# A change to a kernel

A Trainium2 kernel in raw Bass. Each change is traced through the code before it is run; then its result is given, and at the end why.

## The inputs

From the reference program:

~~~python
D_MODEL = 2048
BATCH = 1
SEQ = 256
DEPTH = 1
DEC_BATCH = 8
DEC_SEQ = 1
PAST_LEN = 1024
PAGE_SIZE = 128
N_HEADS = 8
HEAD_DIM = 64
V_DIM = 2 * HEAD_DIM
ATTN_QK = N_HEADS * 2 * HEAD_DIM
ATTN_WIDTH = N_HEADS * V_DIM
D_CONV = 1024
CONV_WIDTH = 3
D_FF = 5632
ROPE_THETA = 500000.0
ROT_DIM = HEAD_DIM // 4
Q_BLOCK = 128
LN_EPS = 1e-5
NEG_INF = -1e30
DEEPNORM_ALPHA = (2.0 * DEPTH) ** 0.25
DEEPNORM_BETA = (8.0 * DEPTH) ** -0.25
SPLIT_SIZES = (ATTN_QK, ATTN_QK, ATTN_WIDTH, D_CONV, D_CONV, D_CONV, D_MODEL, D_MODEL)
SPLIT_OFFSETS = [int(o) for o in np.cumsum(SPLIT_SIZES)[:-1]]
D_IN = int(sum(SPLIT_SIZES))
kernel_name = 'hybrid_diffattn_shortconv_macaron_deepnorm_step'
_drawn_inputs = setup_inputs
def setup_inputs(seed: int = 0) -> dict:
    key = jax.random.key(seed)
    ks = jax.random.split(key, 24)
    n_pages = PAST_LEN // PAGE_SIZE
    n_used = DEC_BATCH * n_pages
    n_pool = n_used + (n_used + 3) // 4
    def nrm(k, shape, scale):
        return jax.random.normal(k, shape, jnp.float32) * scale
    return {
        'x_prompt': nrm(ks[0], (BATCH, SEQ, D_MODEL), 1.0),
        'x_sample': nrm(ks[1], (DEC_BATCH, DEC_SEQ, D_MODEL), 1.0),
        'cache_k': nrm(ks[2], (DEPTH, n_pool, PAGE_SIZE, N_HEADS, V_DIM), 1.0),
        'cache_v': nrm(ks[3], (DEPTH, n_pool, PAGE_SIZE, N_HEADS, V_DIM), 1.0),
        'state_conv': nrm(ks[4], (DEPTH, DEC_BATCH, CONV_WIDTH - 1, D_CONV), 1.0),
        'page_table': jax.random.permutation(ks[5], n_pool)[:n_used].reshape(DEC_BATCH, n_pages).astype(jnp.int32),
        'ln_g': 1.0 + nrm(ks[6], (DEPTH, 3, D_MODEL), 0.02),
        'ln_b': nrm(ks[7], (DEPTH, 3, D_MODEL), 0.02),
        'ffn1_w_gate': nrm(ks[8], (DEPTH, D_MODEL, D_FF), D_MODEL ** -0.5),
        'ffn1_w_up': nrm(ks[9], (DEPTH, D_MODEL, D_FF), D_MODEL ** -0.5),
        'ffn1_w_down': nrm(ks[10], (DEPTH, D_FF, D_MODEL), D_FF ** -0.5 * DEEPNORM_BETA),
        'w_in': nrm(ks[11], (DEPTH, D_MODEL, D_IN), D_MODEL ** -0.5),
        'conv_w': nrm(ks[12], (DEPTH, CONV_WIDTH, D_CONV), CONV_WIDTH ** -0.5),
        'lambda_q1': nrm(ks[13], (DEPTH, HEAD_DIM), 0.1),
        'lambda_k1': nrm(ks[14], (DEPTH, HEAD_DIM), 0.1),
        'lambda_q2': nrm(ks[15], (DEPTH, HEAD_DIM), 0.1),
        'lambda_k2': nrm(ks[16], (DEPTH, HEAD_DIM), 0.1),
        'subln_g': 1.0 + nrm(ks[17], (DEPTH, V_DIM), 0.02),
        'w_attn_out': nrm(ks[18], (DEPTH, ATTN_WIDTH, D_MODEL), ATTN_WIDTH ** -0.5 * DEEPNORM_BETA),
        'w_conv_out': nrm(ks[19], (DEPTH, D_CONV, D_MODEL), D_CONV ** -0.5 * DEEPNORM_BETA),
        'w_o': nrm(ks[20], (DEPTH, D_MODEL, D_MODEL), D_MODEL ** -0.5 * DEEPNORM_BETA),
        'ffn2_w_gate': nrm(ks[21], (DEPTH, D_MODEL, D_FF), D_MODEL ** -0.5),
        'ffn2_w_up': nrm(ks[22], (DEPTH, D_MODEL, D_FF), D_MODEL ** -0.5),
        'ffn2_w_down': nrm(ks[23], (DEPTH, D_FF, D_MODEL), D_FF ** -0.5 * DEEPNORM_BETA),
    }
def setup_inputs(seed=0):
    import zlib
    import numpy as np
    out = dict(_drawn_inputs(seed))
    spreads = {}
    factors = {'lambda_q1': 7.841, 'lambda_k1': 8.0, 'lambda_q2': 7.725, 'lambda_k2': 8.0, 'subln_g': 8.0}
    for name, (base, spread) in spreads.items():
        noise = np.random.default_rng([zlib.crc32(name.encode()), seed]).standard_normal(out[name].shape)
        drawn = base * np.exp(spread * noise) if base else spread * noise
        out[name] = __import__('jax').numpy.asarray(drawn.astype(out[name].dtype))
    for name, factor in factors.items():
        out[name] = (out[name] * factor).astype(out[name].dtype)
    return out
~~~

## The kernel

This version passes the check below. Parts that the changes do not touch are left out, as marked.

~~~python
from contextlib import ExitStack, contextmanager
import numpy as np
import concourse.bass as bass
from concourse import mybir
ALU = mybir.AluOpType
ACT = mybir.ActivationFunctionType
F32 = mybir.dt.float32
F32R = mybir.dt.float32r
I32 = mybir.dt.int32
AX = mybir.AxisListType.X
P = 128
D = 2048
T = 256
B = 8
N = T + B
F = 5632
HEADS, HD, VD = 8, 64, 128
DC = 1024
PAGE, PAGES = 128, 8
DT, FT, AT = D // P, F // P, DC // P
KC, MC = 2, 4
RING = 4
LEAD = 3
WC = MC * P
ALPHA = 2.0 ** 0.25
LN_EPS = 1e-5
NORMS = 3
LAMBDA_INIT = 0.8 - 0.6
SCALE = HD ** -0.5
NEG = -1e30
ROT = 8
SLOTS = PAGES + 1
PT = 2
QUARTERS = 4
class Count:
    def __init__(self, n=0):
        self.n, self.term = n, 0
    def __call__(self, ahead=0):
        return self.term + (self.n + ahead)
    def add(self, by=1):
        self.n += by
        return self()
@contextmanager
def loop(eng, times, *steps):
    with eng.Fori(0, times) as i:
        starts = [c.n for c, _ in steps]
        for c, s in steps:
            c.term = i * s
        yield i
        for (c, s), n in zip(steps, starts):
            assert c.n == n + s, (c.n, n, s)
    for (c, s), n in zip(steps, starts):
        c.term, c.n = 0, n + times * s
class Progress:
    def __init__(self):
        self.split = Count()
        self.landed = [Count() for _ in range(RING)]
        self.tiles = Count()
        self.chunks = Count(RING)
        self.out = [Count(MC), Count(MC)]
    def steps(self, chunks):
        return ((self.split, 2 * chunks), *((slot, 16 * 2 * chunks // RING) for slot in self.landed),
                (self.tiles, 2 * (MC - 1)), (self.chunks, 2 * chunks), (self.out[0], MC), (self.out[1], MC))
    def skip_panel(self, banks, chunks):
        self.tiles.add(MC - 1)
        self.chunks.add(chunks)
        self.out[banks].add(MC)
def program(nc, a, out):
    with ExitStack() as ctx:
        def sem(name):
            return ctx.enter_context(nc.semaphore(name))
        top = nc.sbuf_base
        end = nc.sbuf_usable_end
        def at(name, shape, dt=F32, offset=None):
            nonlocal top
            size = int(np.prod(shape[1:])) * 4
            if offset is None:
                top = -(-top // 32) * 32
                offset, top = top, top + size
            assert offset + size <= end, (name, offset, size, end)
            return nc.alloc_sbuf_tensor_at(name, shape, dt, offset=offset)
        TILE = N * 4
        x_at = (top + 31) // 32 * 32
        x_hi = at("x_hi", [P, DT, N], F32R)
        x_lo = at("x_lo", [P, DT, N], F32R)
        y = at("y", [P, DT, N], F32, x_at)
        y_norm = at("y_norm", [P, DT, N], F32, x_at + DT * TILE)
# ... lines 88 to 93 left out
        ln_g = at("ln_g", [P, 3, DT])
        ln_b = at("ln_b", [P, 3, DT])
# ... lines 96 to 108 left out
        mean = at("mean", [P, N])
        mean_sq = at("mean_sq", [P, N])
        rstd = at("rstd", [P, N])
        eps = at("eps", [P, 2])
        warm = at("warm", [P, 1])
# ... lines 114 to 167 left out
        ps = ctx.enter_context(nc.psum_tensor("ps", [P, 8, 512], F32))
# ... lines 169 to 171 left out
        xs_in = sem("xs_in")
        made = sem("made")
        w_landed = [sem(f"w_landed{i}") for i in range(RING)]
        w_hi_ready = sem("w_hi_ready")
        w_lo_ready = sem("w_lo_ready")
        w_used = sem("w_used")
        tile_done = sem("tile_done")
        out_of = [sem("out_of_banks0"), sem("out_of_banks1")]
        x_hi_ready = sem("x_hi_ready")
        x_ready = sem("x_ready")
        h_hi_ready = sem("h_hi_ready")
        h_ready = sem("h_ready")
        dve_step = sem("dve_step")
        lam_prod_ready = sem("lam_prod_ready")
        lam_sum = sem("lam_sum")
        lam_exp = sem("lam_exp")
        ln_first = sem("ln_first")
        ln_first_sum = sem("ln_first_sum")
        ln_shifted = sem("ln_shifted")
        ln_squared = sem("ln_squared")
        ln_partial = sem("ln_partial")
        ln_sums = sem("ln_sums")
        ln_var = sem("ln_var")
        ln_std = sem("ln_std")
        ln_scaled = sem("ln_scaled")
        ln_out = sem("ln_out")
        turned = sem("turned")
        tok_ready = sem("tok_ready")
# ... lines 200 to 250 left out
        q_scratch = nc.dram_tensor("q_scratch", [B, DC], F32, kind="Internal").ap()
        block = ctx.enter_context(nc.Block())
        K_CH, H_CH, A_CH = DT // KC, FT // KC, AT // KC
        FFN_PAIRS = F // WC
        OUT_PAIRS = D // WC // 2
        C_PAIRS = 3 * DC // (2 * WC)
        G_PAIRS = 2 * D // (2 * WC)
        CONSTS, MADE = 16 * 7, 8
        NORM_AFTER = 3, 5
        V_TURN, K_BACK, FIRST_HEAD, HEAD_CH = 1, 5, 7, 5
        VALUE_PANELS = [K_CH, K_CH, A_CH, A_CH]
        PAGES_AFTER = {K_CH: (3, 3, 2, 2, 2, 2, 2, 0), A_CH: (6, 5, 5, 0)}
        TURN_EVEN = {K_CH: 3, A_CH: 2}
        def through_page(chunks, k):
            c = next(c for c in range(chunks) if sum(PAGES_AFTER[chunks][:c + 1]) >= k)
            return c + 1 + k
        def sums_bank(b):
            return 4 * (1 - b // 2 % 2) + (2 if b % 2 == 0 else 0)
        HEAD_NORM = 3
        def at_head(h):
            return FIRST_HEAD + HEAD_CH * h
# ... lines 272 to 274 left out
        def _(sp):
            n = Count()
            pages = Count()
            def chunk(w, k0, col):
                sp.wait_ge(w_lo_ready, n.add())
                s = (n.n - 1) % RING
                src = w[k0 * P:(k0 + KC) * P, bass.ds(col, WC)].rearrange("(k p) n -> p k n", p=P)
                sp.dma_start(w_raw[:, s], src).then_inc(w_landed[s], 16)
            def ffn(gate, up, down):
                with loop(sp, FFN_PAIRS, (n, 2 * K_CH)) as i:
                    for w in (gate, up):
                        for c in range(K_CH):
                            chunk(w, KC * c, i * WC)
                out_proj(down, H_CH)
            def out_pair(w, chunks, i, part=slice(None)):
                for p, c in [(p, c) for p in range(2) for c in range(chunks)][part]:
                    chunk(w, KC * c, i * (2 * WC) + p * WC)
            def out_proj(w, chunks):
                with loop(sp, OUT_PAIRS, (n, 2 * chunks)) as i:
                    out_pair(w, chunks, i)
            def page_numbers(seq):
                return nc.values_load_multi_w_load_instructions(
                    page_ids[0:1, bass.ds(seq * PAGES, PAGES)], engines=[mybir.EngineType.SP],
                    min_val=0, max_val=a["cache_k"].shape[1] - 1)[1]
            def page(cache, p, dst):
                return sp.dma_start(dst, cache[0, bass.ds(p, 1)].rearrange("a k h e -> (a k) (h e)"))
            def w_in_panel(i, p, after=None):
                for c in range(K_CH):
                    chunk(a["w_in"][0], KC * c, i * (2 * WC) + p * WC)
                    if after is not None:
                        after(c)
            def k_page(seq_ids, j, slot, free):
                sp.wait_ge(k_free, free)
                page(a["cache_k"], seq_ids[j], k_slots[slot]).then_inc(k_landed[slot], 16)
            def w_in_pair(i, seq):
                ids = page_numbers(seq)
                for p in range(2):
                    def keys(c):
                        if c % 2 == 1:
                            j = (p * K_CH + c) // 2
                            k_page(ids, j, j % 2, pages.add())
                    w_in_panel(i, p, keys)
# ... lines 317 to 323 left out
            def keys(c):
                if c == 0:
                    return
                for j in (c - 1,) if c < 2 * K_CH - 1 else (c - 1, c):
                    if j % PAGES == 0:
                        seq_ids[:] = page_numbers(j // PAGES)
                    pages.add()
                    k_page(seq_ids, j % PAGES, j % 4, max(j - 1, 1))
# ... lines 332 to 335 left out
            def v_page(number):
                sp.wait_ge(w_lo_ready, n.add())
                s = (n.n - 1) % RING
                page(a["cache_v"], number, w_raw[:, s].rearrange("p k n -> p (k n)")).then_inc(w_landed[s], 16)
            out_pair(a["w_conv_out"][0], A_CH, 0)
            for p, chunks in enumerate(VALUE_PANELS):
                ids = []
                for c in range(chunks):
                    if chunks == K_CH:
                        chunk(a["w_in"][0], KC * c, (2 + C_PAIRS + G_PAIRS) * (2 * WC) + p * WC)
                    else:
                        chunk(a["w_conv_out"][0], KC * c, 2 * WC + (p - 2) * WC)
                    done = sum(PAGES_AFTER[chunks][:c])
                    for k in range(done, done + PAGES_AFTER[chunks][c]):
                        if k % PAGES == 0:
                            ids = page_numbers(2 * p + k // PAGES)
                        v_page(ids[k % PAGES])
            out_proj(a["w_attn_out"][0], A_CH)
            out_proj(a["w_o"][0], K_CH)
            ffn(a["ffn2_w_gate"][0], a["ffn2_w_up"][0], a["ffn2_w_down"][0])
            y_out = out["y_t"].rearrange("(t p) n -> p t n", p=P)
            for i in range(0, DT, MC):
                sp.wait_ge(ln_out, 2 * DT // KC + (i + MC) // KC)
                sp.dma_start(y_out[:, i:i + MC], y_norm[:, i:i + MC]).then_inc(y_stored, 16)
            sp.wait_ge(y_stored, 16 * DT // MC)
            sp.wait_ge(kv_stored, 16 * 4)
            sp.wait_ge(conv_stored, 16 * 2)
        @block.gpsimd
        def _(pool):
            nc.gpsimd.memset(ones[:], 1.0).then_inc(made, 1)
            nc.gpsimd.memset(ident[:], 0.0).then_inc(made, 1)
            nc.gpsimd.memset(mask[:], 0.0).then_inc(made, 1)
            nc.gpsimd.memset(eps[:, 0:1], LN_EPS / ALPHA ** 2).then_inc(made, 1)
            nc.gpsimd.memset(eps[:, 1:2], LN_EPS).then_inc(made, 1)
            pool.wait_ge(made, 5)
            nc.gpsimd.affine_select(out=ident[:], in_=ident[:], compare_op=ALU.not_equal, fill=1.0, base=0,
                                    pattern=[[-1, P]], channel_multiplier=1).then_inc(made, 1)
            for j in (0, 2):
                nc.gpsimd.affine_select(out=mask[:, j], in_=mask[:, j], compare_op=ALU.is_ge, fill=NEG, base=0,
                                        pattern=[[-1, P]], channel_multiplier=1).then_inc(made, 1)
            pool.dma_start(page_ids[:], a["page_table"]).then_inc(page_ids_in, 16)
            for dst, src in ((ln_g, "ln_g"), (ln_b, "ln_b"), (conv_w, "conv_w"), (conv_state, "state_conv"),
                             (rope_cs, "rope"), (subln, "subln_g"), (lam_in, "lambdas")):
                pool.dma_start(dst[:], a[src]).then_inc(const_in, 16)
            pool.wait_ge(q_kept, 1)
            pool.dma_start(q_scratch, q_s[:]).then_inc(q_stored, 16)
            pool.wait_ge(q_stored, 16)
            for b in range(B):
                pool.dma_start(q_bcast[:, b], q_scratch[b:b + 1].broadcast_to([P, DC])).then_inc(qb_landed, 16)
            pool.wait_ge(qb_landed, 16 * B)
            for page in range(B * PAGES):
                if page < 2 * PAGES:
                    slot, uses = page % 4, page // 4 + 1
                else:
                    slot, uses = page % 2, 2 * PAGES // 4 + (page - 2 * PAGES) // 2 + 1
                pool.wait_ge(k_landed[slot], 16 * uses)
                keys = k_slots[slot]
                nc.gpsimd.tensor_tensor(keys, keys, q_bcast[:, page // PAGES], ALU.mult).then_inc(k_mult, 1)
        @block.tensor
        def _(pe):
            n = Count()
            uses = [Count(), Count()]
            def panel(banks, hi, lo, chunks, after=None, ready=None):
                for c in range(chunks):
                    if after is not None and c > 0:
                        after(c - 1)
                    pe.wait_ge(w_lo_ready, n.add() + RING)
                    s = (n.n - 1) % RING
                    if ready is not None:
                        pe.wait_ge(*ready(c))
                    for m in range(MC):
# ... lines 407 to 421 left out
            def pairs(times, hi, lo, chunks, ready=None):
                with loop(pe, times, (n, 2 * chunks), (uses[0], MC), (uses[1], MC)):
                    for banks in range(2):
                        panel(banks, hi, lo, chunks, ready=ready if banks == 0 else None)
            def x_split(base):
                return lambda c: (x_ready, base + c + 1)
            def pair(hi, lo, chunks, ready=None):
                for banks in range(2):
                    panel(banks, hi, lo, chunks, ready=ready if banks == 0 else None)
            def ffn(k, ready, norm):
                pairs(FFN_PAIRS, x_hi, x_lo, K_CH, x_split(ready))
                pe.wait_ge(h_ready, 1 + FFN_PAIRS * k)
                out_and_norm(norm, h_hi, h_lo, H_CH)
            def banks_free():
                for banks in range(2):
                    pe.wait_ge(out_of[banks], uses[banks](MC))
            def all_features(bank, x, start, stop):
                return nc.tensor.matmul(ps[:, bank, 0:N], ones[:], x, start=start, stop=stop)
            def out_and_norm(k, hi, lo, chunks, ready=None):
                pairs(OUT_PAIRS - 1, hi, lo, chunks, ready)
                def first_tiles(c):
                    if c == NORM_AFTER[0]:
                        pe.wait_ge(ln_first, k)
                        all_features(4, one_sum[:], True, True).then_inc(ln_first_sum, 1)
                def most_tiles(c):
                    if c == NORM_AFTER[1]:
                        pe.wait_ge(ln_partial, k)
                        all_features(0, one_sum[:], True, False)
                        all_features(1, sq_sum[:], True, False)
# ... lines 451 to 460 left out
            def to_tokens(z, j):
                w = P if j < PT else B
                bank = 4 + 2 * j if j < PT else (0 if z is z_v else 2)
                for t in range(AT):
                    mm = nc.tensor.transpose(ps[0:w, bank + t // 4, (t % 4) * P:(t % 4 + 1) * P],
                                             z[:, t, j * P:j * P + w], ident[:])
                mm.then_inc(turned, 1)
            def from_tokens():
                for h in range(HEADS):
                    for j in range(PT):
                        mm = nc.tensor.transpose(ps[:, 4 + h // 2, (h % 2) * T + j * P:(h % 2) * T + (j + 1) * P],
                                                 qk_tok[:, j, h * VD:(h + 1) * VD], ident[:])
                mm.then_inc(back, 1)
            pe.sem_inc(w_used, RING)
            for banks in range(2):
                pe.sem_inc(out_of[banks], MC)
            pe.wait_ge(made, MADE)
            ffn(1, 0, 1)
            pair(x_hi, x_lo, K_CH, ready=x_split(DT // KC))
# ... lines 480 to 483 left out
            def q_back(c):
                if c == 3:
                    pe.wait_ge(roped, 1)
                    from_tokens()
                if c == 5:
                    pe.wait_ge(back_ready, 1)
                    pe.wait_ge(lam_prod_ready, 2)
                    nc.tensor.matmul(ps[:, 7, 0:2], ones[0:HD, :], lam_prod[:], start=True, stop=True).then_inc(lam_sum, 1)
# ... lines 492 to 501 left out
            def prompt_scores(h):
                if h == 0:
                    pe.wait_ge(back_ready, 2)
                else:
                    pe.wait_ge(sc_masked, 2 * h)
                for c in range(2):
                    q, k = z_q[c * HD:(c + 1) * HD, h], z_k[c * HD:(c + 1) * HD, h]
                    nc.tensor.matmul(ps[:, 4 + c, 0:P], q[:, 0:P], k[:, 0:P], start=True, stop=True)
                    mm = nc.tensor.matmul(ps[:, 4 + c, P:3 * P], q[:, P:T], k[:, 0:T], start=True, stop=True)
                mm.then_inc(sc_done, 1)
            def turn_attention(h):
                pe.wait_ge(at_ready, h + 1)
                if h >= 1:
                    pe.wait_ge(att_ready, h)
                for b in range(3):
                    mm = nc.tensor.transpose(ps[:, 6, b * P:(b + 1) * P], attn[:, b], ident[:])
                mm.then_inc(at_turned, 1)
            def prompt_values(h):
                pe.wait_ge(att_ready, h + 1)
                if h >= 1:
                    pe.wait_ge(o_ready, h)
                v = v_tok[:, :, h * VD:(h + 1) * VD]
                nc.tensor.matmul(ps[:, 7, 0:P], v[:, 0], attn_t[:, 0], start=True, stop=True)
                nc.tensor.matmul(ps[:, 7, P:T], v[:, 0], attn_t[:, 1], start=True, stop=False)
                nc.tensor.matmul(ps[:, 7, P:T], v[:, 1], attn_t[:, 2], start=False, stop=True).then_inc(pv_done, 1)
# ... lines 527 to 547 left out
                def head_squares(c):
                    if c == HEAD_NORM:
                        pe.wait_ge(out_of[1], uses[1](MC))
                        pe.wait_ge(o_square, i + 1)
                        nc.tensor.matmul(ps[:, 4], ones[:], o_sqp[:].rearrange("p h n -> p (h n)"),
                                         start=True, stop=True).then_inc(o_sumsq, 1)
# ... lines 554 to 557 left out
            def softmax(c):
                if c == 1:
                    pe.wait_ge(out_of[1], uses[1](MC))
                    pe.wait_ge(ss_max1, 1)
                    nc.tensor.transpose(ps[:, 7, 0:P], s_max[:], ident[:]).then_inc(ss_turned, 1)
                if c == A_CH - 1:
                    pe.wait_ge(ss_diag, 1)
                    nc.tensor.matmul(ps[:, 7, 0:P], ones[:], s_diag[:], start=True, stop=True).then_inc(ss_bcast, 1)
                    pe.wait_ge(ss_shift, 1)
            def softmax_sums(c):
                if c == 2:
                    pe.wait_ge(out_of[0], uses[0](MC))
                    pe.wait_ge(ss_sums, 1)
                    nc.tensor.matmul(ps[:, 0, 0:P], ones[:], s_max[:], start=True, stop=True).then_inc(ss_den, 1)
# ... lines 572 to 574 left out
            def by_head(b, seqs=1):
                place = ps[:, 7 - 4 * (b // 2 % 2), b * HEADS:(b + seqs) * HEADS]
                return place.rearrange("p (b h) -> p b h", b=seqs)
            def page_values(b, j):
                pe.wait_ge(w_lo_ready, n.add() + RING)
                s = (n.n - 1) % RING
                bank = sums_bank(b)
                for w in (w_hi, w_lo):
                    for c in range(KC):
                        mm = nc.tensor.matmul(ps[0:2 * HEADS, bank + c], s_weights[:, b, j].rearrange("p c h -> p (c h)"),
                                              w[:, s, c], start=(j == 0 and w is w_hi), stop=(j == PAGES - 1 and w is w_lo))
                mm.then_inc(w_used, 1)
            def turn_seq(b):
                pe.wait_ge(seq_out, b + 1)
                if b % 2 == 0:
                    for h in range(HEADS):
                        nc.tensor.matmul(by_head(b, 2)[:, :, h], v_s[:, h * VD:(h + 1) * VD],
                                         s_attn[0:B, b:b + 2, PAGES, h],
                                         start=(h == 0), stop=False, skip_group_check=True)
                for h in range(HEADS):
                    mm = nc.tensor.matmul(by_head(b)[:, 0, h:h + 1], s_sums[:, h * VD:(h + 1) * VD], own_head[:, h:h + 1],
                                          start=False, stop=True, skip_group_check=True)
                mm.then_inc(seq_turned, 1)
# ... lines 598 to 625 left out
        def _(sc):
            at_ = Progress()
            n, out_n = at_.split, at_.out
            panels_h = Count()
            def split_hi(times):
                for _ in range(times):
                    s = n.n % RING
                    sc.wait_ge(w_used, n(1))
                    sc.wait_ge(w_landed[s], at_.landed[s].add(16))
                    n.add()
                    nc.scalar.activation(w_hi[:, s], w_raw[:, s], ACT.Copy).then_inc(w_hi_ready, 1)
            def take_out(banks, chunks, func, dst):
                at_.chunks.add(chunks)
                for m in range(MC):
                    if m < MC - 1:
                        sc.wait_ge(tile_done, at_.tiles.add())
                    else:
                        sc.wait_ge(w_used, at_.chunks())
                    nc.scalar.activation(dst(m), ps[:, 4 * banks + m, 0:N], func).then_inc(out_of[banks], 1)
                    out_n[banks].add()
            def ffn(norm):
                with loop(sc, FFN_PAIRS, *at_.steps(K_CH), (panels_h, 1)) as i:
                    split_hi(K_CH - 1)
                    sc.wait_ge(h_ready, panels_h(1))
                    take_out(0, K_CH, ACT.Silu, lambda m: hid[:, m])
                    split_hi(K_CH + 1)
                    at_.skip_panel(1, K_CH)
                    sc.wait_ge(out_of[1], out_n[1]())
                    nc.scalar.activation(h_hi[:, bass.ds(i * MC, MC)], hid[:], ACT.Copy).then_inc(h_hi_ready, 1)
                    panels_h.add()
                out_and_norm(norm, H_CH)
            def only_split(times, chunks):
                with loop(sc, times, *at_.steps(chunks)):
                    split_hi(2 * chunks)
                    at_.skip_panel(0, chunks)
                    at_.skip_panel(1, chunks)
            def square(tiles):
                nc.scalar.activation(y_norm[:, tiles], y[:, tiles], ACT.Square).then_inc(ln_squared, 1)
            def out_and_norm(k, chunks):
                only_split(OUT_PAIRS - 1, chunks)
                ends = [chunks, chunks - (LEAD if k == NORMS else 0)]
                split_hi(2 * LEAD)
                sc.wait_ge(ln_shifted, 2 * k - 1)
                square(slice(0, 2 * MC))
                nc.scalar.activation(warm[:], eps[:, 1:2], ACT.Sqrt)
                split_hi(ends[0] - 2 * LEAD + 2)
                sc.wait_ge(ln_shifted, 2 * k)
                square(slice(2 * MC, 3 * MC))
                split_hi(ends[1] - 2)
                at_.skip_panel(0, chunks)
                at_.skip_panel(1, chunks)
                for m in range(MC):
                    sc.wait_ge(out_of[1], out_n[1](m + 1 - MC))
                    square(slice(DT - MC + m, DT - MC + m + 1))
                sc.wait_ge(ln_var, k)
                nc.scalar.activation(rstd[:], mean_sq[:], ACT.Sqrt, bias=eps[:, 0:1]).then_inc(ln_std, 1)
                for i in range(DT // KC):
                    sc.wait_ge(ln_scaled, (k - 1) * DT // KC + i + 1)
                    for t in range(KC * i, KC * (i + 1)):
                        g, b = ln_g[:, k - 1, t:t + 1], ln_b[:, k - 1, t:t + 1]
                        ins = nc.scalar.activation(y_norm[:, t], y[:, t], ACT.Identity, bias=b, scale=g)
                        if k < NORMS:
                            ins = nc.scalar.activation(x_hi[:, t], y[:, t], ACT.Identity, bias=b, scale=g)
                    ins.then_inc(ln_out, 1)
            def z_pair(tile, func=ACT.Copy):
                for banks in range(2):
                    split_hi(K_CH)
                    take_out(banks, K_CH, func, lambda m: tile(MC * banks + m))
            def tokens(dst, j, bank):
                k = tokens.n = tokens.n + 1
                sc.wait_ge(turned, k)
                w = P if j < PT else B
                nc.scalar.activation(dst, ps[0:w, bank:bank + 2].rearrange("p b n -> p (b n)"), ACT.Copy).then_inc(tok_ready, 1)
            tokens.n = 0
            def turned_back(k, z):
                sc.wait_ge(back, k)
                nc.scalar.activation(z[:, :, 0:T], ps[:, 4:8].rearrange("p b (h t) -> p (b h) t", h=2),
                                     ACT.Copy).then_inc(back_ready, 1)
            x_prompt = a["x_prompt_t"].rearrange("(t p) n -> p t n", p=P)
            quarters = [slice(i, i + DT // QUARTERS) for i in range(0, DT, DT // QUARTERS)]
            for i, q in enumerate(quarters):
                sc.dma_start(y_norm[:, q, 0:T], x_prompt[:, q]).then_inc(x_in[i], 16)
                if i == 0:
                    sc.dma_start(y_norm[:, :, T:N], a["x_sample_t"].rearrange("(t p) n -> p t n", p=P)).then_inc(xs_in, 16)
            for i, q in enumerate(quarters):
                sc.wait_ge(x_in[i], 16)
                if i == 0:
                    sc.wait_ge(xs_in, 16)
                nc.scalar.activation(x_hi[:, q], y_norm[:, q], ACT.Copy).then_inc(x_hi_ready, 1)
                if i < LEAD:
                    split_hi(1)
            sc.wait_ge(made, MADE)
            sc.wait_ge(const_in, CONSTS)
            ffn(norm=1)
            z_pair(lambda m: z_q[:, m])
            tokens(qk_tok[0:B, 2], 2, 2)
            tokens(qk_tok[:, 0], 0, 4)
            tokens(qk_tok[:, 1], 1, 6)
            split_hi(4)
            turned_back(1, z_q)
            split_hi(2)
            sc.wait_ge(lam_sum, 1)
            nc.scalar.activation(lam[:, 0:2], ps[:, 7, 0:2], ACT.Exp).then_inc(lam_exp, 1)
            split_hi(K_CH - 6)
            take_out(0, K_CH, ACT.Copy, lambda m: z_k[:, m])
            split_hi(K_CH)
            take_out(1, K_CH, ACT.Copy, lambda m: z_k[:, MC + m])
            z_pair(lambda m: z_v[:, m])
# ... lines 734 to 739 left out
            def prompt_exp(h):
                sc.wait_ge(sc_max, h + 1)
                for c in range(2):
                    for j in range(2):
                        blocks = prob[:, c, 0:1] if j == 0 else prob[:, c, 1:3]
                        i = 2 * c + j
                        nc.scalar.activation(blocks, blocks, ACT.Exp, bias=stats[:, 4 + i:5 + i],
                                             accum_out=stats[:, 8 + i:9 + i]).then_inc(sc_exp, 1)
            def attention_turned(h):
                sc.wait_ge(at_turned, h + 1)
                if h >= 1:
                    sc.wait_ge(pv_done, h)
                nc.scalar.activation(attn_t[:], ps[:, 6, 0:3 * P].rearrange("p (b q) -> p b q", b=3),
                                     ACT.Copy).then_inc(att_ready, 1)
            def prompt_out(h):
                sc.wait_ge(pv_done, h + 1)
                nc.scalar.activation(o_all[:, h, 0:T], ps[:, 7, 0:T], ACT.Copy).then_inc(o_ready, 1)
            z_all = z_c[:].rearrange("p c t n -> p (c t) n")
            for x in range(LEAD, 2 * C_PAIRS * K_CH + LEAD):
# ... lines 759 to 762 left out
                if x == K_BACK + LEAD:
                    turned_back(2, z_k)
                    sc.wait_ge(tok_ready, 9)
                    for dst, src in (("k_prompt", qk_tok[:, 0:PT]), ("v_prompt", v_tok[:])):
                        sc.dma_start(out[dst].rearrange("(j p) e -> p j e", p=P), src).then_inc(kv_stored, 16)
                    for dst, src in (("k_sample", qk_tok[0:B, 2]), ("v_sample", v_s[:])):
                        sc.dma_start(out[dst], src).then_inc(kv_stored, 16)
                for h in range(HEADS):
                    if x == at_head(h) + HEAD_CH - 1 + LEAD:
# ... lines 772 to 784 left out
            def head_norm(i):
                nc.scalar.activation(o_sqp[:], o_all[:, bass.ds(i * 2, 2), 0:T], ACT.Square).then_inc(o_square, 1)
                split_hi(HEAD_NORM + 1)
                sc.wait_ge(o_sumsq, i + 1)
                nc.scalar.activation(o_sqp[:].rearrange("p h n -> p (h n)"), ps[:, 4], ACT.Sqrt,
                                     bias=eps[:, 1:2], scale=1.0 / VD).then_inc(o_std, 1)
                split_hi(K_CH - (HEAD_NORM + 1))
            sc.wait_ge(o_ready, HEADS)
# ... lines 793 to 808 left out
            sc.wait_ge(ss_shift, 1)
            nc.scalar.activation(scores[:], scores[:], ACT.Exp, scale=SCALE).then_inc(ss_exp, 1)
            sc.wait_ge(o_normed, G_PAIRS - 1)
            nc.scalar.activation(o_sqp[:], o_all[:, HEADS - 2:HEADS, 0:T], ACT.Square).then_inc(o_square, 1)
# ... lines 813 to 818 left out
            def sums_out(b):
                sc.wait_ge(w_used, at_.chunks(through_page(chunks, PAGES * (b % 2 + 1))))
                if b > 0:
                    sc.wait_ge(seq_turned, b)
                bank = sums_bank(b)
                nc.scalar.activation(s_sums[:], ps[0:2 * HEADS, bank:bank + KC].rearrange("p c n -> p (c n)"),
                                     ACT.Copy).then_inc(seq_out, 1)
            for p, chunks in enumerate(VALUE_PANELS):
# ... lines 827 to 829 left out
                if p == 0:
                    split_hi(2)
                    sc.wait_ge(o_sumsq, G_PAIRS)
                    nc.scalar.activation(o_sqp[:].rearrange("p h n -> p (h n)"), ps[:, 6], ACT.Sqrt,
                                         bias=eps[:, 1:2], scale=1.0 / VD).then_inc(o_std, 1)
                split_hi(odd - even - (2 if p == 0 else 0))
                sums_out(2 * p + 1)
# ... lines 837 to 845 left out
            nc.scalar.activation(o_sqs[:], ps[:, 0, 0:B * HEADS], ACT.Sqrt,
                                 bias=eps[:, 1:2], scale=1.0 / VD).then_inc(o_std, 1)
            sc.wait_ge(o_scaled, 1)
            for t in range(0, AT, KC):
# ... lines 850 to 862 left out
        def _(v):
# ... lines 864 to 867 left out
            V = nc.vector
            def then(ins):
                ins.then_inc(dve_step, 1)
                v.wait_ge(dve_step, own.add())
            def split_lo(times, page=None):
                for _ in range(times):
                    s = n.n % RING
                    if page is not None and n.n % 2 == 1:
                        page()
                    v.wait_ge(w_hi_ready, n.add())
                    at_.landed[s].add(16)
                    V.tensor_tensor(w_lo[:, s], w_raw[:, s], w_hi[:, s].bitcast(F32), ALU.subtract).then_inc(w_lo_ready, 1)
            def wait_tile(m, chunks):
                if m == 0:
                    at_.chunks.add(chunks)
                if m < MC - 1:
                    v.wait_ge(tile_done, at_.tiles.add())
                else:
                    v.wait_ge(w_used, at_.chunks())
            def residual(t0, shifted=False):
                part = y[:, bass.ds(t0, MC)]
                then(V.tensor_tensor(part, x_hi[:, bass.ds(t0, MC)].bitcast(F32),
                                     x_lo[:, bass.ds(t0, MC)].bitcast(F32), ALU.add))
                if shifted:
                    then(V.tensor_tensor(part, part, over_tiles(shift[:], MC), ALU.subtract))
            def residual_panel(banks, chunks, t0, factor):
                for m in range(MC):
                    wait_tile(m, chunks)
                    tile = y[:, bass.ds(t0 + m, 1)].rearrange("p a n -> p (a n)")
                    V.scalar_tensor_tensor(tile, ps[:, 4 * banks + m, 0:N], factor, tile,
                                           ALU.mult, ALU.add).then_inc(out_of[banks], 1)
                    out_n[banks].add()
            def over_tiles(x, tiles):
                return x.rearrange("p (a n) -> p a n", a=1).broadcast_to([P, tiles, N])
            def sum_tiles(dst, src):
                return V.tensor_reduce(dst[:], src.rearrange("p t n -> p n t"), AX, ALU.add)
            def out_and_norm(k, chunks, factor):
# ... lines 905 to 913 left out
                sum_tiles(one_sum, y[:, first]).then_inc(ln_first, 1)
                split_lo(LEAD)
                v.wait_ge(ln_first_sum, k)
                then(V.tensor_scalar(shift[:], ps[:, 4, 0:N], 1.0 / (2 * MC * P), None, ALU.mult))
                V.tensor_tensor(y[:, first], y[:, first], over_tiles(shift[:], 2 * MC), ALU.subtract).then_inc(ln_shifted, 1)
                split_lo(chunks - 1 - LEAD)
                residual(2 * MC, shifted=True)
                residual_panel(0, chunks, 2 * MC, factor)
# ... lines 922 to 926 left out
                v.wait_ge(ln_squared, 6 * k - MC)
                sum_tiles(sq_sum, y_norm[:, most]).then_inc(ln_partial, 1)
                residual(3 * MC, shifted=True)
                split_lo(chunks - 3 - (LEAD - 1 if k == NORMS else 0))
                residual_panel(1, chunks, 3 * MC, factor)
                if k < NORMS:
                    split_lo(1)
                v.wait_ge(ln_sums, 2 * k - 1)
                then(V.tensor_scalar(mean[:], ps[:, 0, 0:N], 1.0 / D, None, ALU.mult))
                then(V.tensor_tensor(mean_sq[:], mean[:], mean[:], ALU.mult))
                v.wait_ge(ln_sums, 2 * k)
                V.scalar_tensor_tensor(mean_sq[:], ps[:, 1, 0:N], 1.0 / D, mean_sq[:], ALU.mult,
                                       ALU.subtract).then_inc(ln_var, 1)
                v.wait_ge(ln_std, k)
                then(V.reciprocal(rstd[:], rstd[:]))
                def low_part(i):
                    two = slice(KC * i, KC * (i + 1))
                    v.wait_ge(ln_out, (k - 1) * DT // KC + i + 1)
                    V.tensor_tensor(x_lo[:, two], y_norm[:, two], x_hi[:, two].bitcast(F32), ALU.subtract).then_inc(x_ready, 1)
                for i in range(DT // KC):
                    two = y[:, KC * i:KC * (i + 1)]
                    then(V.tensor_tensor(two, two, over_tiles(mean[:], KC), ALU.subtract))
                    V.tensor_tensor(two, two, over_tiles(rstd[:], KC), ALU.mult).then_inc(ln_scaled, 1)
                    if k < NORMS and i > 0:
                        low_part(i - 1)
                if k < NORMS:
                    low_part(DT // KC - 1)
            def ffn(norm):
                with loop(v, FFN_PAIRS, *at_.steps(K_CH), (panels_h, 1)) as i:
                    split_lo(2 * K_CH - 1)
                    at_.skip_panel(0, K_CH)
                    for m in range(MC):
                        v.wait_ge(out_of[0], out_n[0](m + 1 - MC))
                        wait_tile(m, K_CH)
                        V.tensor_tensor(hid[:, m], hid[:, m], ps[:, MC + m, 0:N], ALU.mult).then_inc(out_of[1], 1)
                    out_n[1].add(MC)
                    split_lo(1)
                    v.wait_ge(h_hi_ready, panels_h.add())
                    V.tensor_tensor(h_lo[:, bass.ds(i * MC, MC)], hid[:],
                                    h_hi[:, bass.ds(i * MC, MC)].bitcast(F32), ALU.subtract).then_inc(h_ready, 1)
                out_and_norm(norm, H_CH, 0.5 / ALPHA)
            def z_pair(page=None):
                split_lo(2 * K_CH, page)
                at_.skip_panel(0, K_CH)
                at_.skip_panel(1, K_CH)
            k_turn = Count()
            def page_scores(seq):
                def one():
                    j = k_turn.n % PAGES
                    keys = k_slots[k_turn.n % 4 if k_turn.n < 2 * PAGES else j % 2]
                    v.wait_ge(k_mult, k_turn.add())
                    dst = scores_flat[:, bass.ds(seq * (SLOTS * 16) + j * 16, 16)]
                    V.tensor_reduce(dst, keys.rearrange("p (g d) -> p g d", d=HD), AX, ALU.add).then_inc(k_free, 1)
                return one
            scores_flat = scores[:].rearrange("p b s c -> p (b s c)")
            def rope():
                for rows, j0, j1 in ((P, 0, PT), (B, PT, PT + 1)):
# ... lines 984 to 990 left out
                    V.tensor_tensor(t[1], x2, sin, ALU.mult)
                    V.tensor_tensor(t[2], x2, cos, ALU.mult)
                    then(V.tensor_tensor(t[3], x1, sin, ALU.mult))
                    V.tensor_tensor(x1, t[0], t[1], ALU.subtract)
                    ins = V.tensor_tensor(x2, t[2], t[3], ALU.add)
                    if j0 == 0:
                        then(ins)
                ins.then_inc(roped, 1)
            v.sem_inc(w_lo_ready, RING)
            v.sem_inc(k_free, 2)
            v.sem_inc(h_ready, 1)
            for i in range(QUARTERS):
                v.wait_ge(x_hi_ready, i + 1)
                q = slice(DT // QUARTERS * i, DT // QUARTERS * (i + 1))
                V.tensor_tensor(x_lo[:, q], y_norm[:, q], x_hi[:, q].bitcast(F32), ALU.subtract
                                ).then_inc(x_ready, DT // QUARTERS // KC)
                if i < LEAD:
                    split_lo(1)
            v.wait_ge(const_in, CONSTS)
            v.wait_ge(made, MADE)
            for c in range(2):
                V.tensor_tensor(lam_prod[:, c:c + 1], lam_in[:, 2 * c:2 * c + 1], lam_in[:, 2 * c + 1:2 * c + 2],
                                ALU.mult).then_inc(lam_prod_ready, 1)
            V.tensor_scalar(neg_eye[:], ident[0:B, 0:B], -NEG, NEG, ALU.mult, ALU.add)
            then(V.tensor_scalar(subln[:], subln[:], 1.0 - LAMBDA_INIT, None, ALU.mult))
            ffn(norm=1)
            z_pair()
            v.wait_ge(tok_ready, 3)
            rope()
            v.wait_ge(roped, 1)
            V.tensor_copy(q_s[:], qk_tok[0:B, PT]).then_inc(q_kept, 1)
            z_pair()
            v.wait_ge(lam_exp, 1)
            then(V.tensor_tensor(lam[:, 2:3], lam[:, 1:2], lam[:, 0:1], ALU.subtract))
            then(V.tensor_scalar(lam[:, 2:3], lam[:, 2:3], -LAMBDA_INIT, None, ALU.add))
            for x in range(LEAD, 2 * K_CH + LEAD):
                split_lo(1)
                while k_turn.n < min(x, 2 * PAGES):
# ... lines 1029 to 1059 left out
            def prompt_attn(h):
# ... lines 1061 to 1069 left out
                for j, b in parts:
                    ins = V.scalar_tensor_tensor(attn[:, b].rearrange("p b k -> p (b k)"),
                                                 prob[:, 1, b].rearrange("p b k -> p (b k)"),
                                                 stats[:, 14 + j:15 + j],
                                                 attn[:, b].rearrange("p b k -> p (b k)"), ALU.mult, ALU.add)
                ins.then_inc(at_ready, 1)
            chunks_c = 2 * C_PAIRS * K_CH
            for x in range(LEAD + 2, chunks_c + LEAD):
# ... lines 1078 to 1088 left out
            def head_norm(i, page):
                v.wait_ge(o_std, i + 1)
                for j in range(2):
                    then(V.reciprocal(o_sqp[:, j], o_sqp[:, j]))
                    o = o_all[:, bass.ds(i * 2 + j, 1), 0:T].rearrange("p a n -> p (a n)")
                    ins = V.scalar_tensor_tensor(o, o, subln[:], o_sqp[:, j], ALU.mult, ALU.mult)
                    if j == 1:
                        ins.then_inc(o_normed, 1)
                    split_lo(1, page)
            page = page_scores(2 + C_PAIRS)
# ... lines 1099 to 1127 left out
            v.wait_ge(conv_stored, 16 * 2)
            V.tensor_tensor(yc_lo[:], conv_o, yc_hi[:].bitcast(F32), ALU.subtract).then_inc(yc_ready, 1)
            with loop(v, G_PAIRS - 2, *at_.steps(K_CH), (k_turn, PAGES), (own, 2)) as i:
                page = page_scores(i + (3 + C_PAIRS))
# ... lines 1132 to 1136 left out
            def gate_tile(c, t):
                return sig[:, c, bass.ds(t, 1)].rearrange("p a n -> p (a n)")
            for banks in range(2):
                v.wait_ge(out_of[banks], out_n[banks]())
            def conv_gated(banks, t0, chunks):
                for m in range(MC):
                    wait_tile(m, chunks)
                    g = sig[:, 1, t0 + m]
                    V.tensor_tensor(g, g, ps[:, 4 * banks + m, 0:N], ALU.mult).then_inc(out_of[banks], 1)
                    out_n[banks].add()
# ... lines 1147 to 1154 left out
            top_score = ps[:, 7, 0:P].rearrange("p (b a c) -> p b a c", b=B, a=1).broadcast_to([P, B, SLOTS, 16])
            V.tensor_tensor(scores[:], scores[:], top_score, ALU.subtract).then_inc(ss_shift, 1)
            conv_gated(0, 0, A_CH)
            split_lo(1)
# ... lines 1159 to 1174 left out
            V.tensor_tensor(s_weights[:, :, :, 1], s_attn[:, :, 0:PAGES], s_weights[:, :, :, 0].bitcast(F32),
                            ALU.subtract).then_inc(pv_weights, 1)
            conv_gated(1, MC, A_CH)
            def seqs_result(p):
                v.wait_ge(seq_turned, 2 * (p + 1))
                b = 2 * p
                V.tensor_copy(o_all[:, :, T + b:T + b + 2].rearrange("p h b -> p b h"),
                              ps[:, 7 - 4 * (p % 2), b * HEADS:(b + 2) * HEADS].rearrange("p (b h) -> p b h", b=2)
                              ).then_inc(seqs_out, 1)
# ... lines 1184 to 1202 left out
            for t in range(0, AT, KC):
                v.wait_ge(o_hi_ready, t // KC + 1)
                V.tensor_tensor(o_lo[:, t:t + KC], o_all[:, t:t + KC], o_hi[:, t:t + KC].bitcast(F32),
                                ALU.subtract).then_inc(o_split, 1)
            panels_m = Count()
            with loop(v, OUT_PAIRS, *at_.steps(A_CH), (panels_m, 2)) as i:
                for banks in range(2):
# ... lines 1210 to 1219 left out
                    v.wait_ge(m_hi_ready, panels_m.add())
                    V.tensor_tensor(m_lo[:, four], sig[:, 1, four], m_hi[:, four].bitcast(F32), ALU.subtract).then_inc(m_ready, 1)
            out_and_norm(2, K_CH, 1.0 / ALPHA)
            ffn(norm=3)
def rope_tables():
    inv = np.power(np.float32(500000.0), -np.arange(0, 2 * ROT, 2, dtype=np.float32) / np.float32(2 * ROT))
    pos = np.full((P, 3), PAGE * PAGES, np.float32)
    for j in range(PT):
        pos[:, j] = np.arange(j * P, (j + 1) * P)
    ang = (pos[:, :, None] * inv.astype(np.float32)).astype(np.float32)
    return np.stack([np.cos(ang), np.sin(ang)], axis=1).astype(np.float32)
_PLAIN = ["cache_k", "cache_v", "ffn1_w_gate", "ffn1_w_up", "ffn1_w_down", "w_in", "w_attn_out", "w_conv_out",
          "w_o", "ffn2_w_gate", "ffn2_w_up", "ffn2_w_down"]
_OUTS = {"y_t": (D, N), "k_prompt": (T, DC), "v_prompt": (T, DC), "k_sample": (B, DC), "v_sample": (B, DC),
         "conv_prompt_t": (DC, 2), "conv_sample_t": (DC, B, 2)}
def kernel(**inputs):
# ... lines 1236 to 1252 left out
    for name, v in arrays.items():
        v = np.ascontiguousarray(v)
        feed["in_" + name] = v
        args[name] = nc.dram_tensor("in_" + name, v.shape, mybir.dt.from_np(v.dtype), kind="ExternalInput").ap()
    for name, shape in _OUTS.items():
        outs[name] = nc.dram_tensor("out_" + name, shape, F32, kind="ExternalOutput").ap()
# ... lines 1259 to 1269 left out
~~~

## The check

Each version is built for the chip and then run in the instruction-level simulator with its race detector on. The run must end, and the outputs must be finite and agree with the reference within bounds. A version can fail by a data race, a semaphore race, a deadlock, NaN or inf, wrong values, a read of memory that it has not written, or a refusal by the build. The simulator fills memory that was never written with NaN and refuses most reads of bytes that still belong to an earlier tile. The race detector takes semaphore waits and drains, with what follows from them, as order. Queue order serves between TensorE's matmuls and transposes, except in the row-tile case below; on another engine it does not order a compute instruction's write after an earlier compute instruction's read, whatever the distance. It also counts as data races, when nothing orders them, two engines on one PSUM bank and 32-partition quadrant, reads included; two matmuls from different row tiles of one tiling mode into one bank and quadrant; and two Pool instructions in which different Q7 cores both read or both write the same 16 partitions, the cores being counted from each operand's start partition. A wait on an engine's compute instruction covers its earlier compute instructions. Most reads of SBUF or PSUM bytes last written under another tensor's name are refused, padding included.

## Change 1, to the kernel above

~~~diff
--- before.py
+++ after.py
@@ -181,6 +181,7 @@
         x_ready = sem("x_ready")
         h_hi_ready = sem("h_hi_ready")
         h_ready = sem("h_ready")
+        pool_step = sem("pool_step")
         dve_step = sem("dve_step")
         lam_prod_ready = sem("lam_prod_ready")
         lam_sum = sem("lam_sum")
@@ -360,6 +361,15 @@
             sp.wait_ge(y_stored, 16 * DT // MC)
             sp.wait_ge(kv_stored, 16 * 4)
             sp.wait_ge(conv_stored, 16 * 2)
+        def low_part(engine, queue, k, i, step, steps):
+            two = slice(KC * i, KC * (i + 1))
+            queue.wait_ge(ln_out, (k - 1) * DT // KC + i + 1)
+            for t in range(KC * i, KC * (i + 1)):
+                ins = engine.tensor_scalar(y_norm[:, t], y_norm[:, t], ln_g[:, k - 1, t:t + 1], ln_b[:, k - 1, t:t + 1],
+                                           ALU.mult, ALU.add)
+            ins.then_inc(step, 1)
+            queue.wait_ge(step, steps.add())
+            engine.tensor_tensor(x_lo[:, two], y_norm[:, two], x_hi[:, two].bitcast(F32), ALU.subtract).then_inc(x_ready, 1)
         @block.gpsimd
         def _(pool):
             nc.gpsimd.memset(ones[:], 1.0).then_inc(made, 1)
@@ -377,6 +387,9 @@
             for dst, src in ((ln_g, "ln_g"), (ln_b, "ln_b"), (conv_w, "conv_w"), (conv_state, "state_conv"),
                              (rope_cs, "rope"), (subln, "subln_g"), (lam_in, "lambdas")):
                 pool.dma_start(dst[:], a[src]).then_inc(const_in, 16)
+            steps = Count()
+            for i in range(1, DT // KC):
+                low_part(nc.gpsimd, pool, 1, i, pool_step, steps)
             pool.wait_ge(q_kept, 1)
             pool.dma_start(q_scratch, q_s[:]).then_inc(q_stored, 16)
             pool.wait_ge(q_stored, 16)
@@ -391,6 +404,8 @@
                 pool.wait_ge(k_landed[slot], 16 * uses)
                 keys = k_slots[slot]
                 nc.gpsimd.tensor_tensor(keys, keys, q_bcast[:, page // PAGES], ALU.mult).then_inc(k_mult, 1)
+            for i in range(1, DT // KC):
+                low_part(nc.gpsimd, pool, 2, i, pool_step, steps)
         @block.tensor
         def _(pe):
             n = Count()
@@ -683,9 +698,8 @@
                     sc.wait_ge(ln_scaled, (k - 1) * DT // KC + i + 1)
                     for t in range(KC * i, KC * (i + 1)):
                         g, b = ln_g[:, k - 1, t:t + 1], ln_b[:, k - 1, t:t + 1]
-                        ins = nc.scalar.activation(y_norm[:, t], y[:, t], ACT.Identity, bias=b, scale=g)
-                        if k < NORMS:
-                            ins = nc.scalar.activation(x_hi[:, t], y[:, t], ACT.Identity, bias=b, scale=g)
+                        dst = x_hi if k < NORMS else y_norm
+                        ins = nc.scalar.activation(dst[:, t], y_norm[:, t], ACT.Identity, bias=b, scale=g)
                     ins.then_inc(ln_out, 1)
             def z_pair(tile, func=ACT.Copy):
                 for banks in range(2):
@@ -707,13 +721,15 @@
                 sc.dma_start(y_norm[:, q, 0:T], x_prompt[:, q]).then_inc(x_in[i], 16)
                 if i == 0:
                     sc.dma_start(y_norm[:, :, T:N], a["x_sample_t"].rearrange("(t p) n -> p t n", p=P)).then_inc(xs_in, 16)
+            sc.wait_ge(made, 5)
+            nc.scalar.activation(warm[:], eps[:, 1:2], ACT.Silu)
             for i, q in enumerate(quarters):
+                if i < LEAD:
+                    split_hi(1)
                 sc.wait_ge(x_in[i], 16)
                 if i == 0:
                     sc.wait_ge(xs_in, 16)
                 nc.scalar.activation(x_hi[:, q], y_norm[:, q], ACT.Copy).then_inc(x_hi_ready, 1)
-                if i < LEAD:
-                    split_hi(1)
             sc.wait_ge(made, MADE)
             sc.wait_ge(const_in, CONSTS)
             ffn(norm=1)
@@ -939,18 +955,12 @@
                                        ALU.subtract).then_inc(ln_var, 1)
                 v.wait_ge(ln_std, k)
                 then(V.reciprocal(rstd[:], rstd[:]))
-                def low_part(i):
+                for i in range(DT // KC):
                     two = slice(KC * i, KC * (i + 1))
-                    v.wait_ge(ln_out, (k - 1) * DT // KC + i + 1)
-                    V.tensor_tensor(x_lo[:, two], y_norm[:, two], x_hi[:, two].bitcast(F32), ALU.subtract).then_inc(x_ready, 1)
-                for i in range(DT // KC):
-                    two = y[:, KC * i:KC * (i + 1)]
-                    then(V.tensor_tensor(two, two, over_tiles(mean[:], KC), ALU.subtract))
-                    V.tensor_tensor(two, two, over_tiles(rstd[:], KC), ALU.mult).then_inc(ln_scaled, 1)
-                    if k < NORMS and i > 0:
-                        low_part(i - 1)
-                if k < NORMS:
-                    low_part(DT // KC - 1)
+                    then(V.tensor_tensor(y[:, two], y[:, two], over_tiles(mean[:], KC), ALU.subtract))
+                    V.tensor_tensor(y_norm[:, two], y[:, two], over_tiles(rstd[:], KC), ALU.mult).then_inc(ln_scaled, 1)
+                    if k < NORMS and i == 1:
+                        low_part(V, v, k, 0, dve_step, own)
             def ffn(norm):
                 with loop(v, FFN_PAIRS, *at_.steps(K_CH), (panels_h, 1)) as i:
                     split_lo(2 * K_CH - 1)
@@ -1000,12 +1010,12 @@
             v.sem_inc(k_free, 2)
             v.sem_inc(h_ready, 1)
             for i in range(QUARTERS):
+                if i < LEAD:
+                    split_lo(1)
                 v.wait_ge(x_hi_ready, i + 1)
                 q = slice(DT // QUARTERS * i, DT // QUARTERS * (i + 1))
                 V.tensor_tensor(x_lo[:, q], y_norm[:, q], x_hi[:, q].bitcast(F32), ALU.subtract
                                 ).then_inc(x_ready, DT // QUARTERS // KC)
-                if i < LEAD:
-                    split_lo(1)
             v.wait_ge(const_in, CONSTS)
             v.wait_ge(made, MADE)
             for c in range(2):
~~~

### Trace

1. The hunks, in order.
 - A new semaphore `pool_step`.
 - A shared helper `low_part(engine, queue, k, i, step, steps)`: it waits on `ln_out`, rewrites `y_norm` with `ln_g`/`ln_b`, waits on its step, writes `x_lo` and increments `x_ready`.
 - Pool runs it for k=1, i=1..7, after the const DMAs.
 - Pool runs it for k=2, i=1..7, after the page multiplies.
 - ACT: one `Identity` per tile, source `y_norm`, destination `x_hi` (k<3) or `y_norm` (k=3).
 - ACT start: `made` ≥ 5, a warm `Silu`, and `split_hi(1)` moved before each quarter.
 - DVE norm: the scaled result goes to `y_norm`; only part i=0 is done by DVE, after i=1 is scaled.
 - DVE start: `split_lo(1)` moved before each quarter.

2. Aliases. `y` is placed at `x_at`, the bytes of `x_hi`; `y_norm` at `x_at + DT * TILE`, the bytes of `x_lo`. Tile t of each pair coincides, TILE = 264·4 = 1056 bytes. Every read in the new flow must therefore use the name last written. DVE writes `y[:, two]`, then `y_norm[:, two]`. ACT reads `y_norm` and writes `x_hi` over dead `y` bytes. The helper reads and writes `y_norm`, then reads `y_norm` and `x_hi` and writes `x_lo` over its own input. Names match at each read.

3. Startup on ACT. Is `eps[:, 1:2]` written before the warm `Silu`? It is the fifth Pool memset, each incrementing `made` by 1, and Pool itself waits for 5 before the three `affine_select` increments. So 5 can only mean the five memsets. `warm` belongs to ACT, and its later writes come after many cross-engine waits.

4. Startup cycle check. `split_hi(1)` with n=0 waits `w_used` ≥ 1, supplied by `pe.sem_inc(w_used, RING)`, and `w_landed[0]` ≥ 16. SP's first chunk waits `w_lo_ready` ≥ 1, supplied by `v.sem_inc(w_lo_ready, RING)`, before any quarter. DVE's `split_lo(1)` needs `w_hi_ready` 1, which ACT gives before `x_hi_ready` 1. Trips 0, 1 and 2 alternate in the same order on both queues; trip 3 has no split. Both still total three splits, so later counts stand and no cycle forms.

5. `y_norm` overwritten by DVE's scaling. Earlier accesses are ACT's squares and DVE's `sum_tiles(sq_sum, y_norm[:, most])`. PE's reads of the last squares are partly left out. DVE's own sum is covered by a later `then` wait on DVE. ACT's squares precede its `Sqrt`, whose `ln_std` DVE waits for. The PE sums are awaited by `v.wait_ge(ln_sums, 2 * k)`, as far as printed lines show. These close.

6. ACT's `x_hi` write over `y`. For i=0, k=1, ACT waits `ln_scaled` ≥ 1, incremented by the DVE multiply that reads `y[:, 0:2]`. The following subtract touches `y[:, 2:4]`. At i=7 the wait is 8. Ordered throughout.

7. Pool's operands. `ln_g` and `ln_b` arrive by DMA, and Pool has no direct wait on `const_in`. ACT executes `sc.wait_ge(const_in, CONSTS)` before `ffn(norm=1)`, and Pool waits on `ln_out` from later ACT instructions, so the order follows transitively. All inputs are SBUF, fp32 or fp32 bitcasts, with `[P, 1]` scalars; nothing is in PSUM. Both halves start at partition 0, so each core rereads only its own partitions, and `queue.wait_ge(step, ...)` separates the two stages. `pool_step` runs 1..7 for k=1 and 8..14 for k=2.

8. Queue placement. For k=1, Pool blocks on `ln_out` 2..8 before `q_kept`; `q_kept` comes after `ffn(norm=1)` on DVE, so nothing upstream needs Pool earlier. For k=2 the page multiplies need keys and `k_landed`, all upstream of the second norm. No hang shows. Because k=3 skips the helper, ACT rewrites `y_norm` in place and SP waits 16 + 2, 4, 6, 8 on `ln_out`; that matches.

9. DVE's part 0. After scaling i=1, DVE waits `ln_out` ≥ 8(k-1)+1, applies g and b to tiles 0 and 1, waits `dve_step`, and writes `x_lo[:, 0:2]` with `x_ready` +1. ACT's read of these tiles precedes its `ln_out`, so the in-place rewrite is safe.

10. Who now increments `x_ready`? The quarters give 4·2 = 8, all from DVE. For k=1, PE runs `x_split(DT // KC)`: chunk c waits `x_ready` ≥ 8+c+1, thus 9 for c=0, meaning tiles 0 and 1 of `x_lo`. The ninth increment should be DVE's i=0, the tenth Pool's i=1.
 Is Pool's i=1 ordered after DVE's i=0? Pool waits only `ln_out` ≥ 2. ACT gives that after `ln_scaled` ≥ 2, which DVE increments immediately before entering its `low_part` for i=0. ACT waits for nothing from that part. Both parts then run concurrently: DVE needs `ln_out` 1, Pool needs `ln_out` 2, and no wait joins them.

11. How far does the disorder reach? For i=2, Pool needs `ln_out` 3, hence `ln_scaled` 3, whose multiply on DVE comes after the `then` wait for its subtract. That wait covers DVE's earlier `x_ready` instruction. So i=2..7 follow i=0; only i=0 and i=1 float. PE's wait of 9 can be met by either engine's increment. If Pool's arrives first, PE could read `x_lo[:, 0:2]` while DVE has not written it. The wait of 10 needs both and is sound. The second norm repeats it: PE's FFN2 first chunk expects the seventeenth increment, again DVE or Pool. The wait is inside the printed `panel` line `pe.wait_ge(*ready(c))`.

12. Could likely timing hide it? DVE starts earlier, and the Trainium skill puts Pool at about half Vector's speed for two-input elementwise work, so the simulated values would probably be right. That speed is not an order, and here the race detector takes only waits and drains, with what follows from them.

13. Weighing. The aliases, constants, startup order and queue placement close. The remaining fault is one semaphore with two unordered incrementers and a PE threshold lying between them, first met after norm 1. The same hole leaves PE's read of `x_lo[:, 0:2]` unordered with DVE's write, but the ambiguous wait comes before that read. The forecast is a semaphore race on `x_ready`, with a data race report as the lesser possibility.

Verdict before the run: it fails with a semaphore race (chance of passing: 12 in 100).

### Result

The version failed with a semaphore race.

~~~text
SemaphoreRace: Pool (I-2962) increments semaphore 119:x_ready from 9 to 10 and is not ordered after PE (I-5888)'s wait for it >= 9, which can be met by DVE (I-16826) (incremented it to 9) and also by this update: on hardware the wait may pass after either.
~~~

## Trying a fix

Steps 10 and 11 found this: Pool (I-2962) is part i=1 taking `x_ready` from 9 to 10, DVE (I-16826) is part i=0, and PE (I-5888) waits for 9. Part 1 needs a wait on part 0's increment; the shared helper gives it in both norms.

~~~diff
--- before.py
+++ after.py
@@ -370,4 +370,5 @@
             ins.then_inc(step, 1)
             queue.wait_ge(step, steps.add())
+            queue.wait_ge(x_ready, k * DT // KC + i)
             engine.tensor_tensor(x_lo[:, two], y_norm[:, two], x_hi[:, two].bitcast(F32), ALU.subtract).then_inc(x_ready, 1)
         @block.gpsimd
~~~

Pool's part 1 now waits for 9 in norm 1 and 17 in norm 2, so its increment follows the ones PE's wait counts. DVE's part 0 waits for 8 or 16, already supplied by the quarters or the previous norm. Parts 2 to 7 wait on their predecessor. DVE's part 0 needs nothing from Pool's part 1, so no cycle forms. A second fault in left-out code, hidden until now, remains the main risk. Chance of passing: 85 in 100.

The patched version passed the check.

The run shows no race left in either norm with the helper's wait; it was not run on a chip. The patch cures the fault: 9 and 17 can come only from DVE. For DVE's part 0 and Pool's parts 2 to 7 the wait repeats order already there. Pool's `y_norm` rewrite may still overlap DVE's part 0; only the overlap of part 1's subtract with it is given up. No second fault showed.

## Why change 1 failed

The rule behind the message is this: where the increments are of equal size, as these two are, a count names its supplier only if every further increment is ordered after the wait, or after the increments that the wait counted. Before the change every printed `x_ready` increment came from DVE, in one queue, so PE's thresholds needed no wait to order one incrementing engine after another.

The result on a chip could be wrong. The Trainium skill's architecture page says that engines synchronise only through semaphores. If Pool's increment landed first, PE could read `x_lo[:, 0:2]` while those bytes still held `y_norm` values.

The trace in hindsight. The trace's forecast was right. Step 10 decided it, by finding no wait between DVE's part 0 and Pool's part 1; step 11 limited the float to i=0 and i=1 and extended it to the second norm, and both hold. The message named only the first norm, and PE's call of `ffn` for the second is left out, so its wait for 17 is inferred from the printed definitions. The patched version also closes the unordered read named in step 13. Its pass settles, for the checker only, the doubts about aliases, start-up order and Pool operands. Step 5 rested partly on left-out PE lines, and step 12's timing was a guess.

To carry over. When work that increments one counting semaphore by equal amounts is split between engines, check for each threshold that every increment it does not count is ordered, directly or through a chain of waits, after the wait or after the increments that the wait counts.
